# A change to a kernel

A Trainium2 kernel in Tile for eight cores. Each change is traced through the code before it is run; then its result is given, and at the end why.

## The inputs

From the reference program:

~~~python
D_MODEL = 1024
BATCH = 1
SEQ = 512
DEPTH = 1
N_HEADS = 8
HEAD_DIM = 64
ATTN_WIDTH = N_HEADS * HEAD_DIM
MOBA_BLOCK = 256
MOBA_TOPK = 3
Q_CHUNK = 128
POOL_WINDOWS = (2, 4, 8, 16)
N_POOL_GROUPS = len(POOL_WINDOWS)
POOL_WIDTH = D_MODEL // 2
POOL_GROUP_IN = POOL_WIDTH // N_POOL_GROUPS
POOL_GROUP_OUT = D_MODEL // N_POOL_GROUPS
N_BRANCHES = 2
IN_PROJ_WIDTH = 3 * ATTN_WIDTH + POOL_WIDTH + N_BRANCHES * D_MODEL
N_EXPERT_GROUPS = 4
EXPERTS_PER_GROUP = 8
N_EXPERTS = N_EXPERT_GROUPS * EXPERTS_PER_GROUP
TOP_K_INNER = 2
EXPERT_HIDDEN = 256
N_ADA = 6
EPS = 1e-6
kernel_name = "hybrid_moba_pool_hiermoe_adaln"
_drawn_inputs = setup_float32
def setup_float32(seed: int = 0) -> dict:
    key = jax.random.key(0)
    ks = jax.random.split(key, 24)
    f32 = jnp.float32
    L, D = DEPTH, D_MODEL
    def nrm(k, shape, s):
        return jax.random.normal(k, shape, f32) * s
    return {
        "x": nrm(ks[0], (BATCH, SEQ, D), 1.0),
        "c": nrm(ks[1], (BATCH, D), 1.0),
        "w_ada": nrm(ks[2], (L, D, N_ADA * D), 0.5 * D ** -0.5),
        "b_ada": nrm(ks[3], (L, N_ADA * D), 0.01),
        "norm1": 1.0 + nrm(ks[4], (L, D), 0.05),
        "w_in": nrm(ks[5], (L, D, IN_PROJ_WIDTH), D ** -0.5),
        "q_norm": 1.0 + nrm(ks[6], (L, HEAD_DIM), 0.05),
        "k_norm": 1.0 + nrm(ks[7], (L, HEAD_DIM), 0.05),
        "w_attn_up": nrm(ks[8], (L, ATTN_WIDTH, D), ATTN_WIDTH ** -0.5),
        "w_pool": nrm(ks[9], (L, N_POOL_GROUPS, POOL_GROUP_IN, POOL_GROUP_OUT), POOL_GROUP_IN ** -0.5),
        "pool_scale": 1.0 + nrm(ks[10], (L, D), 0.1),
        "w_out": nrm(ks[11], (L, D, D), D ** -0.5),
        "norm2": 1.0 + nrm(ks[12], (L, D), 0.05),
        "w_router_g": nrm(ks[13], (L, D, N_EXPERT_GROUPS), D ** -0.5),
        "b_router_g": nrm(ks[14], (L, N_EXPERT_GROUPS), 0.01),
        "w_router_e": nrm(ks[15], (L, D, N_EXPERTS), D ** -0.5),
        "b_router_e": nrm(ks[16], (L, N_EXPERTS), 0.01),
        "w1": nrm(ks[17], (L, N_EXPERT_GROUPS, EXPERTS_PER_GROUP, D, EXPERT_HIDDEN), D ** -0.5),
        "w3": nrm(ks[18], (L, N_EXPERT_GROUPS, EXPERTS_PER_GROUP, D, EXPERT_HIDDEN), D ** -0.5),
        "w2": nrm(ks[19], (L, N_EXPERT_GROUPS, EXPERTS_PER_GROUP, EXPERT_HIDDEN, D), EXPERT_HIDDEN ** -0.5),
    }
def setup_float32(seed=0):
    import zlib
    import numpy as np
    out = dict(_drawn_inputs(seed))
    spreads = {}
    factors = {'b_ada': 4.5,
     'norm1': 5.324,
     'q_norm': 8.0,
     'k_norm': 8.0,
     'pool_scale': 3.319,
     'norm2': 3.939,
     'b_router_g': 8.0,
     'b_router_e': 8.0}
    for name, (base, spread) in spreads.items():
        noise = np.random.default_rng([zlib.crc32(name.encode()), seed]).standard_normal(out[name].shape)
        drawn = base * np.exp(spread * noise) if base else spread * noise
        out[name] = __import__('jax').numpy.asarray(drawn.astype(out[name].dtype))
    for name, factor in factors.items():
        out[name] = (out[name] * factor).astype(out[name].dtype)
    return out
def setup_inputs():
    return {k: jnp.asarray(v).astype(jnp.bfloat16) for k, v in setup_float32(0).items()}
~~~

## The kernel

This version passes the check below.

~~~python
import numpy as np
import ml_dtypes
from concourse import mybir
import concourse.bass as bass
F = mybir.dt.float32
BF = mybir.dt.bfloat16
FR = mybir.dt.float32r
H = mybir.dt.float16
ET = mybir.EngineType
U32 = mybir.dt.uint32
ALU = mybir.AluOpType
ACT = mybir.ActivationFunctionType
AX = mybir.AxisListType
ALL = [list(range(8))]
EIGHT = ("core_a", "core_b", "hbm")
EPS = 1e-6
NEG = -1e30
def input_shard_spec():
    grp = ("core_a", "core_b")
    return {
        "w_ada": (None, EIGHT, None),
        "c": (None, EIGHT),
        "w_pool": (None, grp, None, "hbm"),
        "w1": (None, grp, "hbm", None, None),
        "w3": (None, grp, "hbm", None, None),
        "w2": (None, grp, "hbm", None, None),
    }
def _consts():
    p = np.arange(128)
    cb = np.zeros((128, 768), np.float32)
    cb[:, 0:128] = np.eye(128)
    cb[:, 128:256] = np.where(p[None, :] > p[:, None], NEG, 0.0)
    for r in range(12):
        cb[r, 256 + r] = cb[12 + r, 256 + r] = 1.0
    for r in range(16):
        cb[r, 288 + r] = cb[16 + r, 288 + r] = 1.0
    cb[:, 384:512] = (p[:, None] % 64) < (p[None, :] % 64)
    cb[:, 512:576] = np.arange(64)[None, :] + 1
    cb[:, 640:768] = 1.0
    cf = np.zeros((128, 512 + 32 + 8), np.float32)
    cf[:, 0:512] = np.arange(512)[None, :]
    cf[:, 512:544] = np.arange(32)[None, :]
    cf[:, 544:552] = 64 * np.arange(8)[None, :] + (p[:, None] % 64)
    tab = np.zeros((8, 24), np.float32)
    for i in range(8):
        g = i // 2
        w = 2 ** (g + 1)
        tab[i, 0:4] = [1.0 if j <= g else 0.0 for j in range(4)]
        tab[i, 4] = 1.0 / w
        tab[i, 8:24] = 1.0 / np.minimum(np.arange(16) + 1, w)
    return cb.astype(ml_dtypes.bfloat16), cf, tab
def kernel(tc, ins, outs):
    nc = tc.nc
    cbn, cfn, tabn = _consts()
    cb_d = nc.inline_tensor(cbn, name="kc_cb")
    cf_d = nc.inline_tensor(cfn, name="kc_cf")
    tab_d = nc.inline_tensor(tabn, name="kc_tab")
    with tc.sbuf_pool(name="sb", bufs=1) as sb, tc.psum_pool(name="ps", bufs=8) as pp, \
            tc.sbuf_pool(name="mx", bufs=1) as mxp:
        _body(tc, ins, outs, sb, pp, mxp, cb_d, cf_d, tab_d)
def _body(tc, ins, outs, sb, pp, mxp, cb_d, cf_d, tab_d):
    nc = tc.nc
    V, S, G, T, SY = nc.vector, nc.scalar, nc.gpsimd, nc.tensor, nc.sync
    out = outs[0]
    HAND = {ET.PE, ET.Activation, ET.DVE, ET.SP}
    def st(shape, dt, name, **kw):
        return sb.tile(shape, dt, name=name, **kw)
    def after(a, b):
        tc.add_manual_dep(a.ins, b.ins.name,
                          mybir.DependencyInfo(mybir.DependencyClass.Sync, mybir.DependencyReason.DATA), reason="pace")
    def bank(shape=(128, 512), dt=F, name="bank"):
        return pp.tile(list(shape), dt, name=name, tag="b")
    def bcast(dst, src, pattern, n=None):
        kw = {"repeat": pattern} if " S p" not in pattern.split("->")[0] and "S" not in pattern.split("->")[0] else {"rearrange": pattern}
        with tc.collective(replica_groups=ALL, shared_outs=[dst], sems=1) as cc:
            (recv,) = cc.sems
            inc = cc.remote_dma_broadcast_einops(dst, src, remote_sem=recv, **kw)
            cc.wait_inc(recv, inc, acquire=[dst])
    def warm(n, src, first=None):
        d = bank(name="warm")
        for i in range(n):
            m = T.matmul(d[:], src[:, 0:128], src[:, 0:512], start=True, stop=True)
            if first is not None and i == 0:
                after(m, first)
    ROW = [128, 8, 64]
    with tc.manual_schedule(engines=HAND):
        _early(**locals())
def _early(tc, ins, outs, sb, pp, mxp, cb_d, cf_d, tab_d, nc, V, S, G, T, SY, out, HAND, st, after, bank, bcast, ROW, warm):
    ea = tc.sbuf_pool(name="ea", bufs=1)
    eap = ea.__enter__()
    e1 = tc.sbuf_pool(name="e1", bufs=1)
    e1p = e1.__enter__()
    def et(shape, dt, name, **kw):
        return eap.tile(shape, dt, name=name, **kw)
    S.preload_act_table_set("natural_log_exp_and_others")
    vecs = et([128, 128], BF, "vecs")
    V.memset(vecs[:], 0.0)
    ccol = st([128, 1], BF, "ccol")
    SY.dma_start(out=ccol[:], in_=ins["c"][0, :].rearrange("(p o) -> p o", o=1))
    wada = e1p.tile([128, 6144], BF, name="wada")
    SY.dma_start(out=wada[:, 0:1024], in_=ins["w_ada"][0, :, 0:1024])
    SY.dma_start(out=wada[:, 1024:2048], in_=ins["w_ada"][0, :, 1024:2048])
    cb = st([128, 768], BF, "cb")
    SY.dma_start(out=cb[:, 0:128], in_=cb_d[:, 0:128])
    xt = e1p.tile([128, 4, 1024], BF, name="xt")
    for i in range(4):
        SY.dma_start(out=xt[:, i, :], in_=ins["x"][0, i * 128:(i + 1) * 128, :])
    G.dma_start(out=vecs[0:48, :], in_=ins["b_ada"][0, :].rearrange("(a b) -> a b", b=128))
    G.dma_start(out=vecs[48:56, :], in_=ins["norm1"][0, :].rearrange("(a b) -> a b", b=128))
    G.dma_start(out=vecs[56:64, :], in_=ins["norm2"][0, :].rearrange("(a b) -> a b", b=128))
    G.dma_start(out=vecs[64:65, 0:64], in_=ins["q_norm"][:, :])
    G.dma_start(out=vecs[64:65, 64:128], in_=ins["k_norm"][:, :])
    G.dma_start(out=cb[:, 128:768], in_=cb_d[:, 128:768])
    ident = cb[:, 0:128]
    maskS = cb[:, 128:256]
    sel24 = cb[0:24, 256:268]
    sel32 = cb[0:32, 288:304]
    onesb = cb[:, 640:768]
    pid = SY.partition_id()
    p2 = pid >> 1
    epsc = st([128, 1], F, "epsc")
    V.memset(epsc[:], EPS)
    onesf = et([128, 128], F, "onesf")
    V.memset(onesf[:], 1.0)
    hb = et([128, 128], F, "hb")
    V.memset(hb[:], 0.0)
    V.memset(hb[0:64, 0:64], 1.0 / 64)
    V.memset(hb[64:128, 64:128], 1.0 / 64)
    onesH = et([128, 128], FR, "onesH")
    ones1 = st([128, 2], FR, "ones1")
    V.tensor_copy(onesH[:], hb[:])
    V.tensor_copy(ones1[:], onesf[:, 0:2])
    p32 = et([128, 528], F, "p32")
    sa = et([128, 528], F, "sa")
    sbt = et([128, 528], F, "sbt")
    for z0 in (p32, sa, sbt):
        V.memset(z0[:, 0:16], 0.0)
    th = st([128, 1], F, "th")
    S.activation(th[:], ccol[:], ACT.Exp, scale=-1.0)
    V.tensor_scalar(th[:], th[:], 1.0, None, op0=ALU.add)
    V.reciprocal(th[:], th[:])
    ca = st([128, 1], F, "ca")
    V.tensor_tensor(ca[:], th[:], ccol[:], op=ALU.mult)
    chl = st([128, 2], BF, "chl")
    V.tensor_copy(chl[:, 0:1], ca[:])
    V.tensor_tensor(chl[:, 1:2], ca[:], chl[:, 0:1], op=ALU.subtract)
    mod = st([128, 48], F, "mod")
    def ada_mm(c0, c1, nm):
        n = c1 - c0
        ps = bank((128, n, 2), F, "adaps")
        for j in range(n):
            T.matmul(ps[:, j, :], wada[:, (c0 + j) * 128:(c0 + j + 1) * 128], chl[:], start=True, stop=True)
        return st([128, 8, n], F, "evm" + nm), ps
    def ada_send(every, ps, nm):
        n = every.shape[2]
        part = st([128, n], F, "part" + nm)
        red = V.tensor_reduce(part[:], ps[:], axis=AX.X, op=ALU.add)
        bcast(every[:], part[:], "R p f -> S p R f")
        return red
    def ada_recv(every, c0, c1):
        V.tensor_reduce(mod[:, c0:c1], every[:].rearrange("p r f -> p f r"), axis=AX.X, op=ALU.add)
        V.tensor_tensor(mod[:, c0:c1], mod[:, c0:c1], badaT[:, c0:c1], op=ALU.add)
    eva, adaa = ada_mm(0, 16, "a")
    reda = ada_send(eva, adaa, "a")
    win = et([128, 8, 576], BF, "win")
    wi = ins["w_in"]
    def load_win(off, idx, n, o):
        return SY.dma_start(out=win[:, :, o:o + n], in_=wi[0, :, bass.ds(idx * n + off, n)].rearrange("(k p) n -> p k n", p=128))
    after(load_win(0, pid, 64, 0), reda)
    load_win(512, pid, 64, 64)
    load_win(1024, pid, 64, 128)
    load_win(1536, p2, 128, 192)
    tab = st([128, 24], F, "tab")
    SY.dma_start(out=tab[:], in_=tab_d[bass.ds(pid, 1), :].broadcast_to([128, 24]))
    wpl = st([128, 128], BF, "wpl")
    SY.dma_start(out=wpl[:], in_=ins["w_pool"][0, 0, :, :])
    psb = st([128, 1], BF, "psb")
    SY.dma_start(out=psb[:], in_=ins["pool_scale"][0, bass.ds(pid * 128, 128)].rearrange("(p o) -> p o", o=1))
    xo = e1p.tile([64, 1024], BF, name="xo")
    SY.dma_start(out=xo[:], in_=ins["x"][0, bass.ds(pid * 64, 64), :])
    for i in range(4):
        SY.dma_start(out=wada[:, 2048 + i * 1024:3072 + i * 1024], in_=ins["w_ada"][0, :, 2048 + i * 1024:3072 + i * 1024])
    load_win(2048, pid, 128, 320)
    load_win(3072, pid, 128, 448)
    wup = mxp.tile([128, 8, 1024], BF, name="wup", offset=0)
    upv = ins["w_attn_up"][0, :, :].rearrange("(h d) n -> d h n", d=64)
    for i in range(8):
        SY.dma_start(out=wup[0:64, i, :], in_=upv[:, i, :])
    wr = st([128, 8, 40], BF, "wr")
    br = st([1, 40], BF, "br")
    V.memset(wr[:], 0.0)
    V.memset(br[:], -3e38)
    SY.dma_start(out=wr[:, :, 0:4], in_=ins["w_router_g"][0, :, :].rearrange("(k p) n -> p k n", p=128))
    SY.dma_start(out=wr[:, :, 8:40], in_=ins["w_router_e"][0, :, :].rearrange("(k p) n -> p k n", p=128))
    SY.dma_start(out=br[:, 0:4], in_=ins["b_router_g"][:, :])
    SY.dma_start(out=br[:, 8:40], in_=ins["b_router_e"][:, :])
    wout = mxp.tile([128, 8, 1024], BF, name="wout", offset=16384)
    wov = ins["w_out"][0, :, :].rearrange("(k p) n -> p k n", p=128)
    for i in range(8):
        for h in range(2):
            SY.dma_start(out=wout[:, i, 512 * h:512 * h + 512], in_=wov[:, i, 512 * h:512 * h + 512])
    cf = st([128, 552], F, "cf")
    SY.dma_start(out=cf[:], in_=cf_d[:, :])
    xps = [bank((128, 2, 512), BF, "xp") for _ in range(4)]
    warm(2, wada)
    for i in range(4):
        for k in range(8):
            T.transpose(xps[k // 2][:, k % 2, i * 128:(i + 1) * 128], xt[:, i, k * 128:(k + 1) * 128], ident)
        if i == 2:
            vps = bank((128, 128), BF, "vps")
            T.transpose(vps[:], vecs[:], ident)
    warm(4, xt[:, 0, :])
    ssq = st([128, 4], F, "ssq")
    junk = e1p.tile([128, 1024], BF, name="junk")
    junk2 = e1p.tile([128, 1024], BF, name="junk2")
    S.activation(junk[:], xt[:, 0, :], ACT.Square, accum_out=ssq[:, 0:1])
    S.activation(junk[:], xt[:, 1, :], ACT.Square, accum_out=ssq[:, 1:2])
    V.scalar_tensor_tensor(junk2[:], xt[:, 2, :], 1.0, xt[:, 2, :], op0=ALU.mult, op1=ALU.mult, accum_out=ssq[:, 2:3])
    S.activation(junk[:], xt[:, 3, :], ACT.Square, accum_out=ssq[:, 3:4])
    vt = st([128, 96], F, "vt")
    V.tensor_copy(vt[:], vps[:, 0:96])
    badaT, n1T, n2T = vt[:, 0:48], vt[:, 48:56], vt[:, 56:64]
    gain = st([128, 1], F, "gain")
    V.tensor_scalar(gain[0:64, :], vt[0:64, 64:65], 0.125, None, op0=ALU.mult)
    V.tensor_copy(gain[64:128, :], vt[64:128, 64:65])
    ada_recv(eva, 0, 16)
    A1 = st([128, 8], F, "A1")
    V.scalar_tensor_tensor(A1[:], mod[:, 8:16], 1.0, n1T, op0=ALU.add, op1=ALU.mult)
    hh = et([128, 8, 512], BF, "hh")
    hl = et([128, 8, 512], BF, "hl")
    B1 = st([128, 8, 2], BF, "B1")
    rc = st([128, 12], F, "rc")
    rc2 = st([128, 2, 12], BF, "rc2")
    lnr = st([128, 4], F, "lnr")
    qk = bank(name="qk")
    pz = bank(name="pz")
    zbp = None
    rcT = et([24, 128], BF, "rcT")
    rsb = et([128, 512], F, "rsb")
    rib = et([128, 512], F, "rib")
    zb = st([128, 4], F, "zb")
    def zcol(ps, o, k, parts):
        for h in parts:
            T.matmul(ps[:], win[:, k, o:o + 128], h[:, k, :], start=(k == 0 and h is hh), stop=(k == 7 and h is hl),
                     skip_group_check=True)
    def zshift(g, o, n):
        for k in range(8):
            T.matmul(zbp[0:n, g, :], win[:, k, o:o + n], B1[:, k, :], start=(k == 0), stop=(k == 7))
        V.tensor_reduce(zb[0:n, g:g + 1], zbp[0:n, g, :], axis=AX.X, op=ALU.add)
    def rows(dst, r0):
        for i in range(4):
            T.matmul(dst[:, i * 128:(i + 1) * 128], sel24[:, r0 + i:r0 + i + 1].to_broadcast([24, 128]), rcT[:], start=True, stop=True)
    vz = bank((128, 4, 64), F, "vz")
    ORD = (0, 2, 4, 6, 1, 3, 5, 7)
    def vcol(k):
        for h in (hh, hl):
            for i in range(4):
                T.matmul(vz[:, i, :], h[:, k, i * 128:(i + 1) * 128], win[:, k, 128:192], start=(k == 0 and i == 0 and h is hh),
                         stop=(k == 7 and h is hl), skip_group_check=True)
    def hi(ps, o, k):
        T.matmul(ps[:], win[:, k, o:o + 128], hh[:, k, :], start=(k == 0), stop=False, skip_group_check=True)
    def lo(ps, o, k):
        T.matmul(ps[:], win[:, k, o:o + 128], hl[:, k, :], start=False, stop=(k == 7), skip_group_check=True)
    for ki, k in enumerate(ORD):
        xk = xps[k // 2][:, k % 2, :]
        S.activation(hh[:, k, :], xk, ACT.Copy, scale=A1[:, k:k + 1])
        if ki in (2, 5):
            xf = et([128, 512], F, "xf%d" % ki)
            S.activation(xf[:], xk, ACT.Copy, scale=A1[:, k:k + 1])
            G.tensor_tensor(hl[:, k, :], xf[:], hh[:, k, :], op=ALU.subtract)
        else:
            V.scalar_tensor_tensor(hl[:, k, :], xk, A1[:, k:k + 1], hh[:, k, :], op0=ALU.mult, op1=ALU.subtract)
        hi(qk, 0, k)
        if ki > 0:
            lo(qk, 0, ORD[ki - 1])
        if 2 < ki < 7:
            vcol(ORD[ki - 3])
        if 4 < ki < 7:
            hi(pz, 192, ORD[ki - 5])
        if ki == 6:
            S.copy(rcT[:], rps[:])
        if ki == 3:
            S.activation(lnr[:], ssq[:], ACT.Ln, scale=1.0 / 1024, bias=epsc[:, 0:1])
            S.activation(rc[:, 0:4], lnr[:], ACT.Exp, scale=-0.5)
            S.activation(rc[:, 4:8], lnr[:], ACT.Exp, scale=0.5)
            V.tensor_copy(B1[:, :, 0:1], mod[:, 0:8].unsqueeze(2))
            V.tensor_tensor(B1[:, :, 1:2], mod[:, 0:8].unsqueeze(2), B1[:, :, 0:1], op=ALU.subtract)
            V.tensor_scalar(rc[:, 8:12], ssq[:], EPS / 1024, EPS * EPS, op0=ALU.mult, op1=ALU.add)
            V.tensor_copy(rc2[:, 0, :], rc[:])
            V.tensor_tensor(rc2[:, 1, :], rc[:], rc2[:, 0, :], op=ALU.subtract)
        if ki == 5:
            rps = bank((24, 128), BF, "rps")
            T.transpose(rps[:], rc2[:].rearrange("p a b -> p (a b)"), ident)
    zbp = bank((128, 4, 2), F, "zbp")
    for k in range(8):
        T.matmul(zbp[:, 0, :], win[:, k, 0:128], B1[:, k, :], start=(k == 0), stop=(k == 7))
    V.tensor_reduce(zb[:, 0:1], zbp[:, 0, :], axis=AX.X, op=ALU.add)
    rbp = bank(name="rbp")
    rows(rbp, 4)
    S.copy(rib[:], rbp[:])
    vcol(ORD[4])
    vcol(ORD[5])
    lo(qk, 0, 7)
    qf = et([128, 512], F, "qf")
    qsq = et([128, 512], FR, "qsq")
    rq = et([128, 512], F, "rq")
    qkn = et([128, 512], F, "qkn")
    Lq = et([128, 512], BF, "Lq")
    K1 = et([128, 512], BF, "K1")
    K2 = et([128, 512], BF, "K2")
    vx = et([128, 4, 64], FR, "vx")
    C = [slice(0, 256), slice(256, 512)]
    msq = [bank((128, 256), F, "msq") for _ in range(2)]
    for a in range(2):
        V.scalar_tensor_tensor(qf[:, C[a]], rib[:, C[a]], zb[:, 0:1], qk[:, C[a]], op0=ALU.mult, op1=ALU.add)
        S.activation(qsq[:, C[a]], qf[:, C[a]], ACT.Square)
    def msqmm(a):
        for i in range(2):
            T.matmul(msq[a][:, i * 128:(i + 1) * 128], sel24[:, 8 + 2 * a + i:9 + 2 * a + i].to_broadcast([24, 128]), rcT[:],
                     start=(i == 0), stop=False, skip_group_check=True)
        T.matmul(msq[a][:], onesH[:], qsq[:, C[a]], start=False, stop=True, skip_group_check=True)
    def qnorm(a):
        c = C[a]
        S.activation(rq[:, c], msq[a][:], ACT.Ln)
        S.activation(rq[:, c], rq[:, c], ACT.Exp, scale=-0.5)
        V.scalar_tensor_tensor(qkn[:, c], qf[:, c], gain[:, 0:1], rq[:, c], op0=ALU.mult, op1=ALU.mult)
    def qhi(a):
        c = C[a]
        S.copy(K1[64:128, c], qkn[64:128, c])
        S.copy(Lq[0:64, c], qkn[0:64, c])
        return G.tensor_copy(K1[0:64, c], qkn[64:128, c])
    def qlo(a):
        c = C[a]
        V.tensor_tensor(K2[64:128, c], qkn[64:128, c], K1[64:128, c], op=ALU.subtract)
        V.tensor_tensor(Lq[64:128, c], qkn[0:64, c], Lq[0:64, c], op=ALU.subtract)
        V.tensor_copy(K2[0:64, c], K2[64:128, c])
    rbp2 = bank(name="rbp2")
    vcol(ORD[6])
    vcol(ORD[7])
    rows(rbp2, 0)
    S.copy(rsb[:], rbp2[:])
    evb, adab = ada_mm(16, 48, "b")
    msqmm(0)
    msqmm(1)
    for k in ORD[2:]:
        hi(pz, 192, k)
    for k in range(8):
        lo(pz, 192, k)
    ada_send(evb, adab, "b")
    qnorm(0)
    qnorm(1)
    qhi(0)
    qlo(0)
    kc = qhi(1)
    for i in range(4):
        S.activation(vx[:, i, :], vz[:, i, :], ACT.Copy, scale=rc[:, i:i + 1])
    for i in range(8):
        after(G.tensor_copy(wup[64:128, i, :], wup[0:64, i, :]), kc)
    qlo(1)
    V.tensor_tensor(p32[:, 16:528], pz[:], rsb[:], op=ALU.mult)
    mneg = st([128, 4], F, "mneg")
    den = st([128, 4], F, "den")
    rden = st([128, 4], F, "rden")
    diag = et([128, 4, 128], F, "diag")
    P = et([128, 1280], F, "P")
    POFF = [0, 128, 384, 768]
    pT = [et([128, 384], FR, "pT0"), et([128, 512], FR, "pT1"), et([128, 384], FR, "pT2")]
    PT = {(0, 0): (0, 0), (0, 1): (0, 128), (1, 1): (0, 256), (0, 2): (1, 0), (0, 3): (1, 128), (1, 2): (1, 256), (1, 3): (1, 384),
          (2, 2): (2, 0), (2, 3): (2, 128), (3, 3): (2, 256)}
    at = et([128, 512], BF, "at")
    sps = {}
    def score(i):
        n = 128 * (i + 1)
        ps = sps[i] = bank((128, n), F, "sp")
        T.matmul(ps[:], Lq[:, i * 128:n], K1[:, 0:n], start=True, stop=False)
        T.matmul(ps[:], Lq[:, i * 128:n], K2[:, 0:n], start=False, stop=False)
        T.matmul(ps[:, i * 128:n], ident, maskS, start=False, stop=True)
    def softmax(i):
        n = 128 * (i + 1)
        V.reduce_max(mneg[:, i:i + 1], sps[i][:], axis=AX.X, negate=True)
        S.activation(P[:, POFF[i]:POFF[i] + n], sps[i][:], ACT.Exp, bias=mneg[:, i:i + 1], accum_out=den[:, i:i + 1])
    def recip(i):
        V.reciprocal(rden[:, i:i + 1], den[:, i:i + 1])
        V.tensor_scalar(diag[:, i, :], ident, rden[:, i:i + 1], None, op0=ALU.mult)
    tps = {}
    def turn(i):
        for j in range(i + 1):
            g, c0 = PT[(j, i)]
            if g not in tps:
                tps[g] = bank((128, (384, 512, 384)[g]), F, "tp")
            T.matmul(tps[g][:, c0:c0 + 128], P[:, POFF[i] + 128 * j:POFF[i] + 128 * j + 128], diag[:, i, :], start=True, stop=True)
    avs = {}
    def weigh(a):
        av = avs[a] = bank((64, 256), F, "av")
        n = 2 * a + 2
        for j in range(n):
            lo = max(128 * j, 256 * a)
            g, c0 = PT[(j, lo // 128)]
            w = 256 * a + 256 - lo
            T.matmul(av[:, 256 - w:256], vx[:, j, :], pT[g][:, c0:c0 + w], start=(j == 0), stop=(j == n - 1))
    def attend(a):
        S.activation(at[0:64, C[a]], avs[a][:], ACT.Identity, bias=zb[0:64, 1:2])
        return V.scalar_tensor_tensor(at[64:128, C[a]], avs[a][:], zb[0:64, 1:2], at[0:64, C[a]], op0=ALU.add, op1=ALU.subtract)
    pool_bufs = [p32, sa, sbt, sa, sbt]
    def pool_step(j):
        sh = 1 << j
        V.scalar_tensor_tensor(pool_bufs[j + 1][:, 16:528], pool_bufs[j][:, 16 - sh:528 - sh], tab[:, j:j + 1], pool_bufs[j][:, 16:528],
                               op0=ALU.mult, op1=ALU.add)
    pl = et([128, 512], F, "pl")
    plh = et([128, 512], BF, "plh")
    pll = et([128, 512], BF, "pll")
    def pool_end():
        V.scalar_tensor_tensor(pl[:, 16:512], sbt[:, 32:528], tab[:, 4:5], p32[:, 32:528], op0=ALU.mult, op1=ALU.subtract)
        V.tensor_tensor(pl[:, 0:16], sbt[:, 16:32], tab[:, 8:24], op=ALU.mult)
        V.tensor_tensor(pl[:, 0:16], pl[:, 0:16], p32[:, 16:32], op=ALU.subtract)
    gpre = et([128, 2, 512], F, "gpre")
    gsend = st([128, 2, 512], F, "gsend")
    gpz = bank(name="gpz")
    def gate_lin(q, ps, bias):
        V.tensor_tensor(gpre[:, q, :], ps[:], rsb[:], op=ALU.mult)
        V.tensor_scalar(gpre[:, q, :], gpre[:, q, :], bias, -80.0, op0=ALU.add, op1=ALU.max)
    def gate_exp(q, dst):
        S.activation(gpre[:, q, :], gpre[:, q, :], ACT.Exp, scale=-1.0)
        S.activation(gpre[:, q, :], gpre[:, q, :], ACT.Ln, bias=1.0)
        S.activation(dst, gpre[:, q, :], ACT.Exp, scale=-1.0)
    score(0)
    score(1)
    softmax(0)
    softmax(1)
    ada_recv(evb, 16, 48)
    g1 = mod[:, 16:24]
    A2 = st([128, 8], F, "A2")
    V.scalar_tensor_tensor(A2[:], mod[:, 32:40], 1.0, n2T, op0=ALU.add, op1=ALU.mult)
    B2s = st([128, 8, 2], BF, "B2s")
    V.tensor_copy(B2s[:, :, 0:1], mod[:, 24:32].unsqueeze(2))
    V.tensor_tensor(B2s[:, :, 1:2], mod[:, 24:32].unsqueeze(2), B2s[:, :, 0:1], op=ALU.subtract)
    m2 = st([128, 2, 2, 8], BF, "m2")
    V.tensor_copy(m2[:, :, 0, :], B2s[:].rearrange("p k q -> p q k"))
    V.tensor_copy(m2[:, 0, 1, :], mod[:, 40:48])
    V.tensor_tensor(m2[:, 1, 1, :], mod[:, 40:48], m2[:, 0, 1, :], op=ALU.subtract)
    gaz = bank(name="gaz")
    for k in range(2):
        zcol(gaz, 320, k, (hh, hl))
    score(2)
    score(3)
    softmax(2)
    softmax(3)
    recip(0)
    recip(1)
    for k in range(2, 8):
        zcol(gaz, 320, k, (hh, hl))
    for g, o, n in ((1, 128, 64), (2, 320, 128), (3, 448, 128)):
        for k in range(8):
            T.matmul(zbp[0:n, g, :], win[:, k, o:o + n], B1[:, k, :], start=(k == 0), stop=(k == 7))
    pool_step(0)
    for g, n in ((1, 64), (2, 128), (3, 128)):
        V.tensor_reduce(zb[0:n, g:g + 1], zbp[0:n, g, :], axis=AX.X, op=ALU.add)
    gate_lin(0, gaz, zb[:, 2:3])
    for k in range(4):
        zcol(gpz, 448, k, (hh, hl))
    turn(0)
    turn(1)
    S.copy(pT[0][:], tps[0][:])
    gate_exp(0, gsend[:, 0, :])
    recip(2)
    recip(3)
    pool_step(1)
    pool_step(2)
    pool_step(3)
    pool_end()
    S.copy(plh[:], pl[:])
    V.tensor_tensor(pll[:], pl[:], plh[:], op=ALU.subtract)
    for k in range(4, 8):
        zcol(gpz, 448, k, (hh, hl))
    gate_lin(1, gpz, zb[:, 3:4])
    turn(2)
    turn(3)
    weigh(0)
    psc = st([128, 1], F, "psc")
    V.tensor_copy(psc[:], psb[:])
    S.activation(gpre[:, 1, :], gpre[:, 1, :], ACT.Exp, scale=-1.0)
    S.copy(pT[1][:], tps[1][:])
    S.activation(gpre[:, 1, :], gpre[:, 1, :], ACT.Ln, bias=1.0)
    V.tensor_copy(pT[2][:], tps[2][:])
    bp = bank(name="bp")
    T.matmul(bp[:], wpl[:], plh[:], start=True, stop=False)
    T.matmul(bp[:], wpl[:], pll[:], start=False, stop=True)
    weigh(1)
    S.activation(gpre[:, 1, :], gpre[:, 1, :], ACT.Exp, scale=-1.0)
    attend(0)
    at_done = attend(1)
    V.scalar_tensor_tensor(gsend[:, 1, :], bp[:], psc[:, 0:1], gpre[:, 1, :], op0=ALU.mult, op1=ALU.mult)
    xops = bank((128, 8, 64), BF, "xops")
    for k in range(8):
        T.transpose(xops[:, k, :], xo[:, k * 128:(k + 1) * 128], ident[0:64, 0:64])
    xoT = st(ROW, F, "xoT")
    S.copy(xoT[:], xops[:])
    m2p = bank((32, 128), BF, "m2p")
    T.transpose(m2p[:], m2[:].rearrange("p a b c -> p (a b c)"), ident)
    m2T = st([32, 128], BF, "m2T")
    V.tensor_copy(m2T[:], m2p[:])
    arecv = st([128, 8, 64], BF, "arecv")
    grecv = st([128, 8, 2, 64], F, "grecv")
    with tc.collective(replica_groups=ALL, shared_outs=[arecv[:], grecv[:]], sems=2) as cc:
        inca = cc.remote_dma_broadcast_einops(arecv[:], at[:], remote_sem=cc.sems[0], rearrange="R p (S t) -> S p R t")
        incg = cc.remote_dma_broadcast_einops(grecv[:], gsend[:], remote_sem=cc.sems[1], rearrange="R p g (S t) -> S p R g t")
        cc.wait_inc(cc.sems[0], inca, acquire=[arecv[:]])
        cc.wait_inc(cc.sems[1], incg, acquire=[grecv[:]])
    brp = bank((128, 40), F, "brp")
    for k in range(8):
        for q in range(2):
            T.matmul(brp[:], B2s[:, k, q:q + 1].to_broadcast([128, 128]), wr[:, k, :], start=(k == 0 and q == 0), stop=False)
    T.matmul(brp[:], onesb[0:1, :], br[:], start=False, stop=True)
    brow = st([128, 40], F, "brow")
    V.tensor_copy(brow[:], brp[:])
    g2r = st([128, 2, 512], F, "g2r")
    b2r = st([128, 512], F, "b2r")
    bps = bank(name="b2ps")
    for hf in range(2):
        for c in range(4):
            r = hf * 4 + c
            T.matmul(bps[hf * 64:hf * 64 + 64, c * 128:(c + 1) * 128], sel32[:, r:r + 1].to_broadcast([32, 64]), m2T[:], start=True, stop=True)
    S.copy(b2r[:], bps[:])
    for hf in range(2):
        gps = bank(name="gps")
        for c in range(4):
            r = 8 + hf * 4 + c
            T.matmul(gps[:, c * 128:(c + 1) * 128], sel32[:, r:r + 1].to_broadcast([32, 128]), m2T[:], start=True, stop=True)
        S.copy(g2r[:, hf, :], gps[:])
    e1.__exit__(None, None, None)
    la = tc.sbuf_pool(name="la", bufs=1, reuse_waits="tile")
    lap = la.__enter__()
    def lt(shape, dt, name, **kw):
        return lap.tile(shape, dt, name=name, **kw)
    w13 = [(lt if e > 1 else st)([128, 2, 8, 256], BF, "w13_%d" % e) for e in range(4)]
    w2 = [(lt if e > 1 else st)([128, 2, 1024], BF, "w2_%d" % e) for e in range(4)]
    for e in range(4):
        for q, nm in enumerate(("w1", "w3")):
            for h in range(4):
                ld = SY.dma_start(out=w13[e][:, q, 2 * h:2 * h + 2], in_=ins[nm][0, 0, e, 256 * h:256 * h + 256, :].rearrange("(k p) n -> p k n", p=128))
                if e == 2 and q == h == 0:
                    after(ld, at_done)
        for h in range(4):
            SY.dma_start(out=w2[e][:, h // 2, 512 * (h % 2):512 * (h % 2) + 512], in_=ins["w2"][0, 0, e, 128 * (h // 2):128 * (h // 2) + 128, 512 * (h % 2):512 * (h % 2) + 512])
    _late(**locals())
    la.__exit__(None, None, None)
    ea.__exit__(None, None, None)
def _late(mxp, nc, tc, V, S, G, T, SY, out, st, lt, after, bank, bcast, ROW, ident, onesb, ones1, cb, cf, wup, wout, wr, epsc,
          arecv, grecv, xoT, g1, A2, brow, g2r, b2r, w13, w2, warm, **_):
    tri2 = cb[:, 384:512]
    iota1 = cb[:, 512:576]
    iota512 = cf[:, 0:512]
    iota32 = cf[:, 512:544]
    iota4 = cf[:, 512:516]
    tokid = cf[:, 544:552]
    bap = [bank((128, 2, 64), F, "bap") for _ in range(4)]
    mg = st(ROW, F, "mg")
    mh = st(ROW, BF, "mh")
    ml = st(ROW, BF, "ml")
    x2 = st(ROW, F, "x2")
    xa = st(ROW, F, "xa")
    x2h = st(ROW, BF, "x2h")
    x2l = st(ROW, BF, "x2l")
    sq2 = st([128, 8, 2, 64], FR, "sq2")
    h2h = st(ROW, BF, "h2h")
    h2l = st(ROW, BF, "h2l")
    PAIR = [slice(2 * m, 2 * m + 2) for m in range(4)]
    for n in range(8):
        for r in range(8):
            T.matmul(bap[n // 2][:, n % 2, :], wup[:, r, n * 128:(n + 1) * 128], arecv[:, r, :], start=(r == 0), stop=(r == 7))
    def mlo(m):
        c = PAIR[m]
        G.tensor_tensor(ml[:, c], mg[:, c], mh[:, c], op=ALU.subtract)
    for m in range(4):
        c = PAIR[m]
        V.tensor_tensor(mg[:, c], bap[m][:], grecv[:, c, 0, :], op=ALU.mult)
        V.tensor_tensor(mg[:, c], mg[:, c], grecv[:, c, 1, :], op=ALU.add)
        S.copy(mh[:, c], mg[:, c])
        if m:
            mlo(m - 1)
    mlo(3)
    mo = [bank((128, 2, 64), F, "mo") for _ in range(4)]
    def proj(n, k):
        for w in (mh, ml):
            T.matmul(mo[n // 2][:, n % 2, :], wout[:, k, n * 128:(n + 1) * 128], w[:, k, :],
                     start=(n % 2 == 0 and k == 0 and w is mh), stop=(k == 7 and w is ml), skip_group_check=True)
    for m in range(2):
        for n in range(8):
            for k in (2 * m, 2 * m + 1):
                proj(n, k)
    for m in range(4):
        c = PAIR[m]
        for n in (2 * m, 2 * m + 1):
            for k in range(4, 8):
                proj(n, k)
        for n in (2 * m, 2 * m + 1):
            V.scalar_tensor_tensor(x2[:, n, :], mo[m][:, n % 2, :], g1[:, n:n + 1], xoT[:, n, :], op0=ALU.mult, op1=ALU.add)
        V.tensor_tensor(xa[:, c], x2[:, c], A2[:, c].unsqueeze(2).to_broadcast([128, 2, 64]), op=ALU.mult)
        S.copy(h2h[:, c], xa[:, c])
        S.activation(sq2[:, c], x2[:, c].unsqueeze(2).to_broadcast([128, 2, 2, 64]), ACT.Square)
        G.tensor_tensor(h2l[:, c], xa[:, c], h2h[:, c], op=ALU.subtract)
    warm(4, wout[:, 0, :])
    ms2 = bank((128, 2), F, "ms2")
    lp = bank((128, 40), F, "lp")
    htp = bank((128, 512), BF, "htp")
    for m in range(4):
        for k in (2 * m, 2 * m + 1):
            T.matmul(ms2[:], sq2[:, k].rearrange("p a b -> p (a b)"), ones1[:, 0:2], start=(k == 0), stop=(k == 7))
        for k in (2 * m, 2 * m + 1):
            dh, j = k // 4, k % 4
            T.transpose(htp[dh * 64:dh * 64 + 64, j * 128:(j + 1) * 128], h2h[:, k, :], ident)
        for k in (2 * m, 2 * m + 1):
            for hf in (0, 64):
                for w in (h2h, h2l):
                    T.matmul(lp[hf:hf + 64, :], w[:, k, :], wr[:, k, :], start=(k == 0 and w is h2h), stop=(k == 7 and w is h2l),
                             skip_group_check=True)
    warm(12, wout[:, 0, :])
    rs2 = st([128, 1], F, "rs2")
    S.activation(rs2[:], ms2[:, 0:1], ACT.Ln, scale=1.0 / 1024, bias=epsc[:, 0:1])
    S.activation(rs2[:], rs2[:], ACT.Exp, scale=-0.5)
    ht = st([128, 512], BF, "ht")
    V.scalar_tensor_tensor(ht[:], htp[:], rs2[:, 0:1], b2r[:], op0=ALU.mult, op1=ALU.add)
    hg = mxp.tile([128, 8, 512], BF, name="hg", offset=0)
    lg = st([128, 40], F, "lg")
    V.scalar_tensor_tensor(lg[:], lp[:], rs2[:, 0:1], brow[:], op0=ALU.mult, op1=ALU.add)
    gl = lg[:, 0:8]
    g8 = st([128, 8], F, "g8")
    V.max(out=g8[:], in_=gl)
    gi = st([128, 8], U32, "gi")
    V.max_index(out=gi[:], in_max=g8[:], in_values=gl)
    gif = st([128, 1], F, "gif")
    V.tensor_copy(gif[:], gi[:, 0:1])
    gneg = st([128, 1], F, "gneg")
    V.tensor_scalar(gneg[:], g8[:, 0:1], -1.0, None, op0=ALU.mult)
    gex = st([128, 4], F, "gex")
    gsum = st([128, 1], F, "gsum")
    S.activation(gex[:], lg[:, 0:4], ACT.Exp, bias=gneg[:, 0:1], accum_out=gsum[:])
    pen = st([128, 4], F, "pen")
    V.tensor_scalar(pen[:], iota4, gif[:, 0:1], 1.0, op0=ALU.is_equal, op1=ALU.subtract)
    el = st([128, 4, 8], F, "el")
    V.scalar_tensor_tensor(el[:], pen[:].unsqueeze(2).to_broadcast([128, 4, 8]), 1e30,
                           lg[:, 8:40].rearrange("p (a b) -> p a b", a=4), op0=ALU.mult, op1=ALU.add)
    e8 = st([128, 8], F, "e8")
    elf = el[:].rearrange("p a b -> p (a b)")
    V.max(out=e8[:], in_=elf)
    eneg = st([128, 1], F, "eneg")
    V.tensor_scalar(eneg[:], e8[:, 0:1], -1.0, None, op0=ALU.mult)
    ex = st([128, 1], F, "ex")
    S.activation(ex[:], e8[:, 1:2], ACT.Exp, bias=eneg[:, 0:1])
    S.preload_act_table_set("exp_and_others")
    ei = st([128, 8], U32, "ei")
    V.max_index(out=ei[:], in_max=e8[:], in_values=elf)
    eif = st([128, 2], F, "eif")
    V.tensor_copy(eif[:], ei[:, 0:2])
    w12 = st([128, 2], F, "w12")
    V.scalar_tensor_tensor(w12[:, 0:1], ex[:], 1.0, gsum[:], op0=ALU.add, op1=ALU.mult)
    V.reciprocal(w12[:, 0:1], w12[:, 0:1])
    V.tensor_tensor(w12[:, 1:2], w12[:, 0:1], ex[:], op=ALU.mult)
    cm = st([128, 32], F, "cm")
    cm2 = st([128, 32], F, "cm2")
    cm_first = V.tensor_scalar(cm[:], iota32, eif[:, 0:1], w12[:, 0:1], op0=ALU.is_equal, op1=ALU.mult)
    V.tensor_scalar(cm2[:], iota32, eif[:, 1:2], w12[:, 1:2], op0=ALU.is_equal, op1=ALU.mult)
    V.tensor_tensor(cm[:], cm[:], cm2[:], op=ALU.add)
    cg = st([128, 8, 4], F, "cg")
    with tc.collective(replica_groups=ALL, shared_outs=[hg[:], cg[:]], sems=2) as cc:
        inch = cc.remote_dma_broadcast_einops(hg[:], ht[:], remote_sem=cc.sems[0], repeat="R p f -> S p R f")
        incc = cc.remote_dma_broadcast_einops(cg[:], cm[:], remote_sem=cc.sems[1], rearrange="R p (S e) -> S p R e")
        cc.wait_inc(cc.sems[1], incc, acquire=[cg[:]])
        cc.wait_inc(cc.sems[0], inch, acquire=[hg[:]])
    ind = st([128, 8, 4], BF, "ind")
    V.tensor_scalar(ind[:], cg[:], 0.0, None, op0=ALU.is_gt)
    posp = bank((128, 8, 4), F, "posp")
    T.matmul(posp[:], tri2[0:64, :], ind[0:64], start=True, stop=False)
    for r in range(7):
        T.matmul(posp[:, r + 1:8, :], onesb[0:64, :], ind[0:64, r:r + 1, :].to_broadcast([64, 7 - r, 4]),
                 start=False, stop=(r == 6))
    pos = st([128, 8, 4], BF, "pos")
    V.scalar_tensor_tensor(pos[:], posp[:], 1.0, ind[:], op0=ALU.add, op1=ALU.mult)
    oh = mxp.tile([128, 2, 8, 2, 64], BF, name="oh", offset=28672)
    gb = [[bank((128, 4, 128), F, "gb") for _ in range(2)] for _ in range(2)]
    xg = mxp.tile([128, 2, 8, 128], BF, name="xg", offset=24576)
    val = st([128, 8, 5], H, "val")
    for pr in range(2):
        for r in range(8):
            V.tensor_tensor(oh[:, pr, r], pos[:, r, 2 * pr:2 * pr + 2].unsqueeze(2).to_broadcast([128, 2, 64]),
                            iota1.unsqueeze(1).to_broadcast([128, 2, 64]), op=ALU.is_equal)
    for pr in range(2):
        for r in range(8):
            for j in range(4):
                for dh in range(2):
                    T.matmul(gb[pr][dh][:, j, :], hg[dh * 64:dh * 64 + 64, r, j * 128:(j + 1) * 128],
                             oh[dh * 64:dh * 64 + 64, pr, r].rearrange("p a b -> p (a b)"), start=(r == 0 and j == 0), stop=(r == 7),
                             skip_group_check=True)
        V.tensor_copy(xg[:, pr, 0:4, :], gb[pr][0][:])
        S.copy(xg[:, pr, 4:8, :], gb[pr][1][:])
        if pr == 0:
            V.tensor_copy(val[:, :, 0:4], cg[:])
            V.tensor_copy(val[:, :, 4:5], tokid.unsqueeze(2))
    hid = lt([128, 4, 2, 64], BF, "hid")
    y = lt([128, 2, 2, 512], BF, "y")
    def down(pr):
        yp = [bank(name="yp"), bank(name="yp")]
        for hf in range(2):
            for fc in range(2):
                for q in range(2):
                    e = 2 * pr + q
                    T.matmul(yp[hf][q * 64:q * 64 + 64, :], hid[:, e, fc, :], w2[e][:, fc, hf * 512:(hf + 1) * 512],
                             start=(fc == 0), stop=(fc == 1))
        for c in range(2):
            for hf in range(2):
                f = slice(c * 256, c * 256 + 256)
                V.tensor_tensor(y[:, pr, hf, f], yp[hf][:, f], g2r[:, hf, f], op=ALU.mult)
    def up(e):
        ab = bank((128, 2, 2, 64), F, "ab")
        for m in range(2):
            for fc in range(2):
                for k in range(8):
                    T.matmul(ab[:, m, fc, :], w13[e][:, m, k, fc * 128:(fc + 1) * 128], xg[:, e // 2, k, e % 2 * 64:e % 2 * 64 + 64],
                             start=(k == 0), stop=(k == 7))
        tt = st([128, 2, 64], F, "tt%d" % e)
        S.activation(tt[:], ab[:, 0], ACT.Tanh, scale=0.5)
        V.scalar_tensor_tensor(tt[:], tt[:], 1.0, ab[:, 0], op0=ALU.add, op1=ALU.mult)
        V.tensor_tensor(hid[:, e], tt[:], ab[:, 1], op=ALU.mult)
    up(0)
    up(1)
    slp = bank((128, 2, 5), F, "slp")
    for pr in range(2):
        for r in range(8):
            T.matmul(slp[:, pr, :], oh[0:64, pr, r].rearrange("p a b -> p (a b)"), val[0:64, r, :],
                     start=(r == 0), stop=(r == 7))
    sl = st([128, 2, 2], F, "sl")
    for pr in range(2):
        V.tensor_copy(sl[:, pr, 0:1], slp[:, pr, 4:5])
        for q in range(2):
            V.tensor_scalar(sl[q * 64:q * 64 + 64, pr, 1:2], slp[q * 64:q * 64 + 64, pr, 2 * pr + q:2 * pr + q + 1],
                            0.5, None, op0=ALU.mult)
    sm = lt([128, 2, 512], BF, "sm")
    for pr in range(2):
        V.tensor_scalar(sm[:, pr, :], iota512, sl[:, pr, 0:1], sl[:, pr, 1:2], op0=ALU.is_equal, op1=ALU.mult)
    S.copy(x2h[:], x2[:])
    G.tensor_tensor(x2l[:], x2[:], x2h[:], op=ALU.subtract)
    up(2)
    down(0)
    up(3)
    down(1)
    part = [mxp.tile([128, 8, 256], BF, name="part%d" % c, offset=16384 + 4096 * c) for c in range(2)]
    precv = [mxp.tile([128, 8, 256], BF, name="precv%d" % c, offset=8192 + 4096 * c) for c in range(2)]
    og = [mxp.tile([128, 8, 256], BF, name="og%d" % c, offset=24576 + 4096 * c) for c in range(2)]
    o = [st([128, 256], BF, "o%d" % c) for c in range(2)]
    fin = [None, None]
    ov = out[0, :, :].rearrange("(r t) (h f) -> h t r f", r=8, h=2)
    with tc.collective(replica_groups=ALL, shared_outs=[t[:] for t in precv + og], sems=4) as cc:
        sems = cc.sems
        for c in range(2):
            for s2 in range(4):
                op = bank((128, 2, 256), F, "op")
                for q in range(2):
                    s = 2 * s2 + q
                    for pr in range(2):
                        for dh in range(2):
                            T.matmul(op[dh * 64:dh * 64 + 64, q, :], sm[:, pr, s * 64:(s + 1) * 64], y[:, pr, dh, c * 256:(c + 1) * 256],
                                     start=(pr == 0), stop=(pr == 1))
                (S.copy if s2 % 2 else V.tensor_copy)(part[c][:, 2 * s2:2 * s2 + 2, :], op[:])
            inc = cc.remote_dma_broadcast_einops(precv[c][:], part[c][:], remote_sem=sems[c], rearrange="R p S f -> S p R f")
        for c in range(2):
            cc.wait_inc(sems[c], inc, acquire=[precv[c][:]])
            fin = bank((128, 256), F, "fin")
            for j in range(2):
                for w in (x2h, x2l):
                    for dh in range(2):
                        T.matmul(fin[dh * 64:dh * 64 + 64, j * 128:(j + 1) * 128], w[:, dh * 4 + 2 * c + j, :], ident,
                                 start=(j == 0 and w is x2h), stop=False, skip_group_check=True)
            for r in range(8):
                T.matmul(fin[:], ident, precv[c][:, r, :], start=False, stop=(r == 7), skip_group_check=True)
            V.tensor_copy(o[c][:, 0:128], fin[:, 0:128])
            S.copy(o[c][:, 128:256], fin[:, 128:256])
            inc2 = cc.remote_dma_broadcast_einops(og[c][:], o[c][:], remote_sem=sems[2 + c], repeat="R p f -> S p R f")
        for c in range(2):
            cc.wait_inc(sems[2 + c], inc2, acquire=[og[c][:]])
    for c in range(2):
        SY.dma_start(out=ov[0][:, :, c * 256:(c + 1) * 256], in_=og[c][0:64])
        S.dma_start(out=ov[1][:, :, c * 256:(c + 1) * 256], in_=og[c][64:128])
~~~

## The check

Each version is built for the chip and then run in the instruction-level simulator with its race detector on. The run must end, and the outputs must be finite and agree with the reference within bounds. A version can fail by a data race, a semaphore race, a deadlock, NaN or inf, wrong values, a read of memory that it has not written, or a refusal by the build. The simulator fills memory that was never written with NaN and refuses most reads of bytes that still belong to an earlier tile. Tile gives a tile its slot at its first write; tiles of one tag take their slots in the order in which the code first writes them, while other ready work may be reordered; a deadlock over slots is found when the kernel is built. The race detector takes semaphore waits and drains, with what follows from them, as order. Queue order serves between TensorE's matmuls and transposes, except in the row-tile case below; on another engine it does not order a compute instruction's write after an earlier compute instruction's read, whatever the distance. It also counts as data races, when nothing orders them, two engines on one PSUM bank and 32-partition quadrant, reads included; two matmuls from different row tiles of one tiling mode into one bank and quadrant; and two Pool instructions in which different Q7 cores both read or both write the same 16 partitions, the cores being counted from each operand's start partition. A wait on an engine's compute instruction covers its earlier compute instructions. Most reads of SBUF or PSUM bytes last written under another tensor's name are refused, padding included.

## Change 1, to the kernel above

~~~diff
--- before.py
+++ after.py
@@ -45,7 +45,7 @@
     for i in range(8):
         g = i // 2
         w = 2 ** (g + 1)
-        tab[i, 0:4] = [1.0 if j <= g else 0.0 for j in range(4)]
+        tab[i, 0:1] = np.array([16 - w], np.int32).view(np.float32)
         tab[i, 4] = 1.0 / w
         tab[i, 8:24] = 1.0 / np.minimum(np.arange(16) + 1, w)
     return cb.astype(ml_dtypes.bfloat16), cf, tab
@@ -131,10 +131,8 @@
     V.tensor_copy(onesH[:], hb[:])
     V.tensor_copy(ones1[:], onesf[:, 0:2])
     p32 = et([128, 528], F, "p32")
-    sa = et([128, 528], F, "sa")
     sbt = et([128, 528], F, "sbt")
-    for z0 in (p32, sa, sbt):
-        V.memset(z0[:, 0:16], 0.0)
+    V.memset(p32[:, 0:16], 0.0)
     th = st([128, 1], F, "th")
     S.activation(th[:], ccol[:], ACT.Exp, scale=-1.0)
     V.tensor_scalar(th[:], th[:], 1.0, None, op0=ALU.add)
@@ -347,8 +345,10 @@
     for k in range(8):
         lo(pz, 192, k)
     ada_send(evb, adab, "b")
+    lag = nc.values_load(tab[0:1, 0:1].bitcast(mybir.dt.int32), engines=(ET.DVE,), min_val=0, max_val=14)
     qnorm(0)
     qnorm(1)
+    S.preload_act_table_set("exp_and_others")
     qhi(0)
     qlo(0)
     kc = qhi(1)
@@ -401,14 +401,11 @@
     def attend(a):
         S.activation(at[0:64, C[a]], avs[a][:], ACT.Identity, bias=zb[0:64, 1:2])
         return V.scalar_tensor_tensor(at[64:128, C[a]], avs[a][:], zb[0:64, 1:2], at[0:64, C[a]], op0=ALU.add, op1=ALU.subtract)
-    pool_bufs = [p32, sa, sbt, sa, sbt]
-    def pool_step(j):
-        sh = 1 << j
-        V.scalar_tensor_tensor(pool_bufs[j + 1][:, 16:528], pool_bufs[j][:, 16 - sh:528 - sh], tab[:, j:j + 1], pool_bufs[j][:, 16:528],
-                               op0=ALU.mult, op1=ALU.add)
     pl = et([128, 512], F, "pl")
     plh = et([128, 512], BF, "plh")
     pll = et([128, 512], BF, "pll")
+    def pool_sum():
+        V.tensor_tensor_scan(sbt[:, 16:528], p32[:, 16:528], p32[:, bass.ds(lag, 512)], 0.0, op0=ALU.add, op1=ALU.subtract)
     def pool_end():
         V.scalar_tensor_tensor(pl[:, 16:512], sbt[:, 32:528], tab[:, 4:5], p32[:, 32:528], op0=ALU.mult, op1=ALU.subtract)
         V.tensor_tensor(pl[:, 0:16], sbt[:, 16:32], tab[:, 8:24], op=ALU.mult)
@@ -416,19 +413,18 @@
     gpre = et([128, 2, 512], F, "gpre")
     gsend = st([128, 2, 512], F, "gsend")
     gpz = bank(name="gpz")
-    def gate_lin(q, ps, bias):
+    zbh = st([128, 2], F, "zbh")
+    def gate_lin(q, ps):
         V.tensor_tensor(gpre[:, q, :], ps[:], rsb[:], op=ALU.mult)
-        V.tensor_scalar(gpre[:, q, :], gpre[:, q, :], bias, -80.0, op0=ALU.add, op1=ALU.max)
-    def gate_exp(q, dst):
-        S.activation(gpre[:, q, :], gpre[:, q, :], ACT.Exp, scale=-1.0)
-        S.activation(gpre[:, q, :], gpre[:, q, :], ACT.Ln, bias=1.0)
-        S.activation(dst, gpre[:, q, :], ACT.Exp, scale=-1.0)
+    def gate_tanh(q, dst):
+        S.activation(dst, gpre[:, q, :], ACT.Tanh, scale=0.5, bias=zbh[:, q:q + 1])
     score(0)
     score(1)
     softmax(0)
     softmax(1)
     ada_recv(evb, 16, 48)
-    g1 = mod[:, 16:24]
+    g1 = st([128, 8], F, "g1")
+    V.tensor_scalar(g1[:], mod[:, 16:24], 0.5, None, op0=ALU.mult)
     A2 = st([128, 8], F, "A2")
     V.scalar_tensor_tensor(A2[:], mod[:, 32:40], 1.0, n2T, op0=ALU.add, op1=ALU.mult)
     B2s = st([128, 8, 2], BF, "B2s")
@@ -445,51 +441,50 @@
     score(3)
     softmax(2)
     softmax(3)
+    for g, n in ((1, 64), (2, 128), (3, 128)):
+        V.tensor_reduce(zb[0:n, g:g + 1], zbp[0:n, g, :], axis=AX.X, op=ALU.add)
     recip(0)
     recip(1)
-    for k in range(2, 8):
-        zcol(gaz, 320, k, (hh, hl))
     for g, o, n in ((1, 128, 64), (2, 320, 128), (3, 448, 128)):
         for k in range(8):
             T.matmul(zbp[0:n, g, :], win[:, k, o:o + n], B1[:, k, :], start=(k == 0), stop=(k == 7))
-    pool_step(0)
-    for g, n in ((1, 64), (2, 128), (3, 128)):
-        V.tensor_reduce(zb[0:n, g:g + 1], zbp[0:n, g, :], axis=AX.X, op=ALU.add)
-    gate_lin(0, gaz, zb[:, 2:3])
+    for k in range(2, 8):
+        zcol(gaz, 320, k, (hh, hl))
+    pool_sum()
+    pool_end()
+    S.copy(plh[:], pl[:])
+    V.tensor_scalar(zbh[:], zb[:, 2:4], 0.5, None, op0=ALU.mult)
+    gate_lin(0, gaz)
     for k in range(4):
         zcol(gpz, 448, k, (hh, hl))
     turn(0)
     turn(1)
     S.copy(pT[0][:], tps[0][:])
-    gate_exp(0, gsend[:, 0, :])
+    gate_tanh(0, gsend[:, 0, :])
     recip(2)
     recip(3)
-    pool_step(1)
-    pool_step(2)
-    pool_step(3)
-    pool_end()
-    S.copy(plh[:], pl[:])
     V.tensor_tensor(pll[:], pl[:], plh[:], op=ALU.subtract)
     for k in range(4, 8):
         zcol(gpz, 448, k, (hh, hl))
-    gate_lin(1, gpz, zb[:, 3:4])
+    gate_lin(1, gpz)
     turn(2)
     turn(3)
     weigh(0)
     psc = st([128, 1], F, "psc")
     V.tensor_copy(psc[:], psb[:])
-    S.activation(gpre[:, 1, :], gpre[:, 1, :], ACT.Exp, scale=-1.0)
     S.copy(pT[1][:], tps[1][:])
-    S.activation(gpre[:, 1, :], gpre[:, 1, :], ACT.Ln, bias=1.0)
+    gate_tanh(1, gpre[:, 1, :])
+    S.preload_act_table_set("natural_log_exp_and_others")
     V.tensor_copy(pT[2][:], tps[2][:])
     bp = bank(name="bp")
     T.matmul(bp[:], wpl[:], plh[:], start=True, stop=False)
     T.matmul(bp[:], wpl[:], pll[:], start=False, stop=True)
     weigh(1)
-    S.activation(gpre[:, 1, :], gpre[:, 1, :], ACT.Exp, scale=-1.0)
+    bpe = et([128, 512], F, "bpe")
+    S.activation(bpe[:], bp[:], ACT.Copy, scale=psc[:, 0:1])
     attend(0)
     at_done = attend(1)
-    V.scalar_tensor_tensor(gsend[:, 1, :], bp[:], psc[:, 0:1], gpre[:, 1, :], op0=ALU.mult, op1=ALU.mult)
+    V.scalar_tensor_tensor(gsend[:, 1, :], gpre[:, 1, :], 1.0, bpe[:], op0=ALU.add, op1=ALU.mult)
     xops = bank((128, 8, 64), BF, "xops")
     for k in range(8):
         T.transpose(xops[:, k, :], xo[:, k * 128:(k + 1) * 128], ident[0:64, 0:64])
@@ -573,7 +568,7 @@
         G.tensor_tensor(ml[:, c], mg[:, c], mh[:, c], op=ALU.subtract)
     for m in range(4):
         c = PAIR[m]
-        V.tensor_tensor(mg[:, c], bap[m][:], grecv[:, c, 0, :], op=ALU.mult)
+        V.scalar_tensor_tensor(mg[:, c], grecv[:, c, 0, :], 1.0, bap[m][:], op0=ALU.add, op1=ALU.mult)
         V.tensor_tensor(mg[:, c], mg[:, c], grecv[:, c, 1, :], op=ALU.add)
         S.copy(mh[:, c], mg[:, c])
         if m:
~~~

### Trace

1. The hunks in order, without judgement.
 - `_consts`: `tab[i, 0:1]` now carries the int32 bits of `16 - w` instead of four masks.
 - `sa` is dropped from pool `ea`; only `p32[:, 0:16]` is zeroed.
 - `lag` is loaded from `tab` into a DVE register, and a table preload is placed after `qnorm(1)`.
 - `pool_step` becomes one `tensor_tensor_scan` from `p32` into `sbt`.
 - The gates become Tanh, with new `zbh`; `gate_lin` loses its bias and clamp.
 - `g1` becomes a tile holding half of `mod[:, 16:24]`.
 - The three reduces of `zbp` into `zb` move up to just after `softmax(3)`; the `zbp` matmuls now come before the second `gaz` loop.
 - The pool work moves up; `bpe` is added; the `natural_log_exp_and_others` set is preloaded again after the second Tanh.
 - `gsend[:, 1]` and `mg` use `(t + 1) * v`.

2. Does `lag` hold the right number? For core 0, g = 0, w = 2 and lag = 14. Cores 2 and 3 have w = 4 and lag 12; cores 6 and 7 have w = 16 and lag 0. The bits are stored as a float32 table and moved by the plain DMA into `tab`, float32 to float32, so nothing is cast. The load reads `tab[0:1, 0:1]` bitcast to int32, and its bounds 0 and 14 cover every core. `SY.dma_start(out=tab[:], ...)` stands far earlier in program order, so the read has a writer. `tab[:, 4]` and `tab[:, 8:24]` are untouched, and columns 1 to 3 have no reader left.

3. Is the scan in bounds and is it the window sum? The slice `p32[:, bass.ds(lag, 512)]` spans at most columns 14 to 525 of 528. At step t the state gains `p32[16+t]` and loses `p32[16-w+t]`. For w = 2, t = 0 subtracts column 14, which is zeroed padding; t = 2 subtracts column 16, the first datum. For w = 16, t = 15 subtracts column 15, still zero, and t = 16 subtracts column 16. At t = 511 the window holds the last w values. Columns 0 to 15 come from `V.memset(p32[:, 0:16], 0.0)` and 16 to 527 from the `pz` multiply. Both inputs lie in SBUF at start partition 0, so the quadrant hang condition does not arise. `pool_end` reads `sbt` only from column 16, so losing the memset of `sbt[:, 0:16]` leaves no unwritten read there.

4. Gate algebra: sigmoid(z) = 0.5·(1 + tanh(z/2)). The activation uses scale 0.5 and bias `zbh`, half of `zb[:, 2:4]`. Then `mg` = (1+t0)·bap + (1+t1)·bp·psc, which is twice the former value; `g1` halves it before `x2`. Since `proj` is linear, the factors cancel. `_late` receives the new `g1` through `**locals()`, and `g1[:, n:n + 1]` is still a [128, 1] operand for n = 0 to 7.

5. Table sets: the second preload follows the Ln of `qnorm`. After it come Copy, Exp for `softmax`, and Tanh; the Trainium skill puts exp and tanh together in `exp_and_others`, with the cheap fillers in every set. The next Ln is in `rs2`, after the preload of `natural_log_exp_and_others`. No Ln runs in the interval.

6. Space: `sa` frees 2112 bytes per partition in `ea` and `bpe` takes 2048. `zbh` and `g1` add 40 bytes before padding. Growth is small.

7. The moved reduces: what has written `zbp` when they read it? The tile is `zbp = bank((128, 4, 2), F, "zbp")`. Its first write is `T.matmul(zbp[:, 0, :], ...)` for k = 0 to 7, which covers group 0 alone: two float32 columns, 8 bytes per partition. After it, `V.tensor_reduce(zb[:, 0:1], zbp[:, 0, :], ...)` is a sound pair. Next comes the new place:
 `for g, n in ((1, 64), (2, 128), (3, 128)):`
 `V.tensor_reduce(zb[0:n, g:g + 1], zbp[0:n, g, :], ...)`
 It stands directly after `softmax(3)`. Trip g = 1 reads bytes 8 to 15 of partitions 0 to 63; g = 2 reads 16 to 23 of all 128 partitions; g = 3 reads 24 to 31.

8. Is there any writer of these bytes under this tile's name before that? `zshift` would write them, but no line calls it. The only other writer is `T.matmul(zbp[0:n, g, :], win[:, k, o:o + n], B1[:, k, :], ...)` for groups 1 to 3, which now stands after the reduces and after `recip(0)` and `recip(1)`. In the version before, the same loop stood ahead of the reduces. Dependencies are taken from the traced access history, so these reduces get no read-after-write edge to the later matmuls. The matmuls instead get a write-after-read edge to the reduces. The order is therefore fixed the wrong way on every schedule: DVE reads first and TensorE writes second.

9. What lies in those bytes? `bank` draws from tag `b` with 8 buffers. Tiles written before `zbp` include `adaps`, four `xp`, two `warm`, `vps`, `qk`, `pz`, `vz` and `rps`, twelve in all, so `zbp` sits in a reused bank. Bytes 8 to 31 either still belong to a former tile or were never written. The first is refused as a stale read; the second holds the NaN fill of memory that the kernel has not written. Group 0's matmul does not help: `start=True` clears written-bits over the bank, but leaves the data outside the output alone.

10. Could the reads be harmless? `zb[0:64, 1:2]` is the bias of `attend`, and `zbh` takes `zb[:, 2:4]`. No later line recomputes them, so wrong values would reach the output even if the read were permitted.

11. Remaining places. `bpe` is written by ScalarE from `bp` after both matmuls stop, and read by DVE from SBUF under its own name. In `mg`, `scalar_tensor_tensor` takes only `bap` from PSUM, which is legal. `gsend[:, 0, :]` is written by Tanh before the broadcast. None competes as an earlier failure.

12. Weighing: the pool rewrite, gates and table sets close. The reduces that precede their producing matmuls are certain on every schedule, and would be met at g = 1 as a read of bytes that this tile has not written. A NaN further on or wrong values would only follow from it. The forecast is a refused read.

Verdict before the run: it reads memory that it has not written, or goes out of bounds (chance of passing: 3 in 100).

### Result

The version read memory that it had not written, or went out of bounds.

~~~text
concourse.bass_interp.WorkerFailure: Worker process crashed during simulation: 1 (exit code 1), 2 (exit code 1), 3 (exit code 1), 5 (exit code 1), 6 (exit code 1), 7 (exit code 1), 8 (exit code 1)
Worker 1 raised RuntimeError: Attempt to read data for psum tensor zbp_394 (id: 13) accessed memory that's potentially conflicting with
- xp_239 (line 72, id: 2)
(The other workers' errors are in this exception's `raised`, and on stderr.)
~~~

## Trying a fix

Steps 7 to 9 found it: the moved reduces read groups 1 to 3 of `zbp` before their matmuls. Worker 1 reports zbp_394 (id 13) over bytes of xp_239 (id 2, line 72), the former tile of a reused bank. The reduces have to follow those matmuls.

~~~diff
--- before.py
+++ after.py
@@ -442,6 +442,4 @@
     softmax(2)
     softmax(3)
-    for g, n in ((1, 64), (2, 128), (3, 128)):
-        V.tensor_reduce(zb[0:n, g:g + 1], zbp[0:n, g, :], axis=AX.X, op=ALU.add)
     recip(0)
     recip(1)
@@ -449,4 +447,6 @@
         for k in range(8):
             T.matmul(zbp[0:n, g, :], win[:, k, o:o + n], B1[:, k, :], start=(k == 0), stop=(k == 7))
+    for g, n in ((1, 64), (2, 128), (3, 128)):
+        V.tensor_reduce(zb[0:n, g:g + 1], zbp[0:n, g, :], axis=AX.X, op=ALU.add)
     for k in range(2, 8):
         zcol(gaz, 320, k, (hh, hl))
~~~

Each reduce now follows the matmuls that fill its group, so Tile gives it a read-after-write wait, and `zb` is complete before `zbh` and `attend` read it. No tile is added, and the bank of `zbp` is released after its last reduce, before `gpz` is first written in program order. The remaining risk is what the refusal hid: the register-offset scan and its operation order, the Tanh gates and their table sets. All trace as correct. Chance of passing: 88 in 100.

The patched version passed the check.

The pass confirms the reordering, and with it the scan and Tanh gates in this kernel; none of these hunks was tested alone, and the patched version was not run on a chip. The patch cures the fault with no order beyond the real dependency. It gives up only the reduces' place ahead of `recip(0)`; they still stand before the second `gaz` loop. No other place needs mending.

## Why change 1 failed

The deciding rule is the check's: most reads of bytes that still belong to an earlier tile are refused, these reduces' reads among them. Before the change, code order protected these lines, since the matmuls of groups 1 to 3 stood ahead of the reduces. A chip would be harmed: it does not refuse the read, and sums of stale values would fill columns 1 to 3 of `zb`, which bias `attend` and, through `zbh`, both gates.

The trace in hindsight. The forecast was right, and for the real cause. Steps 7 to 9 decided it, and their facts hold: group 0 alone written, the producing loop traced after the reduces, and a reused bank. Step 9's count of twelve holds too: `pz` is first written at ki = 5 and `vz` at ki = 3, both before `zbp`.

The result settles step 9's open choice between a former tile and never written: a former tile, `xp`.

To carry over. When reads of a tile are moved earlier, find for each slice read the line that writes it under that name, and check that this line is traced first; a write to another slice of the same tile does not count.
